# A change to a kernel

A Trainium2 kernel in raw Bass. Each change is traced through the code before it is run; then its result is given, and at the end why.

## The inputs

From the reference program:

~~~python
D_MODEL = 1024
BATCH = 1
SEQ = 256
DEPTH = 1
CONV_DIM = 512
CONV_WIDTH = 31
GLA_HEADS = 4
GLA_DK = 128
GLA_DV = 256
GLA_LOWRANK = 16
GLA_TAU = 16.0
GLA_CHUNK = 64
QK_DIM = GLA_HEADS * GLA_DK
V_DIM = GLA_HEADS * GLA_DV
N_BRANCH = 2
N_GROUPS = 4
EXPERTS_PER_GROUP = 8
N_EXPERTS = N_GROUPS * EXPERTS_PER_GROUP
TOP_K = 2
D_EXPERT = 512
EPS = 1e-6
N_MOD = 6
IN_SIZES = (2 * CONV_DIM, QK_DIM, QK_DIM, V_DIM, V_DIM, GLA_LOWRANK, N_BRANCH * D_MODEL)
IN_DIM = 2 * CONV_DIM + 2 * QK_DIM + 2 * V_DIM + GLA_LOWRANK + N_BRANCH * D_MODEL
ATTN_GROUPS = ((128, 1), (512, 4), (2048, 16))
N_ATTN_GROUPS = len(ATTN_GROUPS)
HEADS_PER_GROUP = 6
ATTN_HEADS = N_ATTN_GROUPS * HEADS_PER_GROUP
HEAD_DIM = 64
ATTN_WIDTH = ATTN_HEADS * HEAD_DIM
ATTN_OUT_WIDTH = HEADS_PER_GROUP * HEAD_DIM
REL_BUCKETS = 32
REL_MAX_DISTANCE = 2048
POOL_WINDOWS = (2, 4, 8, 16)
POOL_WIDTH = D_MODEL
POOL_GROUP = POOL_WIDTH // len(POOL_WINDOWS)
SSD_INNER = D_MODEL
SSD_HEAD_DIM = 64
def setup_inputs(seed=0):
    out = dict(first_inputs(seed))
    for name, value in second_inputs(seed + 1).items():
        if name != "x":
            out[name + "_2"] = value
    return out
def setup_inputs(seed=0):
    import zlib
    import numpy as np
    out = dict(_drawn_inputs(seed))
    spreads = {}
    factors = {'g_norm1': 3.339,
     'b_dw': 8.0,
     'g_conv_ln': 6.402,
     'b_conv_ln': 8.0,
     'b_conv_pw': 8.0,
     'b_a2': 8.0,
     'g_gla_norm': 6.684,
     'g_norm2': 2.878,
     'b_router_g': 8.0,
     'b_router_e': 8.0,
     'rel_bias_2': 7.733,
     'ln1_g_2': 3.582,
     'b_gate_2': 8.0,
     'ssd_conv_b_2': 4.74,
     'ssd_norm_w_2': 6.52,
     'ln2_g_2': 4.694,
     'ffn_conv_b_2': 4.837,
     'final_g_2': 25.873,
     'ssd_d_2': 49.206}
    for name, (base, spread) in spreads.items():
        noise = np.random.default_rng([zlib.crc32(name.encode()), seed]).standard_normal(out[name].shape)
        drawn = base * np.exp(spread * noise) if base else spread * noise
        out[name] = __import__('jax').numpy.asarray(drawn.astype(out[name].dtype))
    for name, factor in factors.items():
        out[name] = (out[name] * factor).astype(out[name].dtype)
    return out
~~~

## The kernel

This version passes the check below. Parts that the changes do not touch are left out, as marked.

~~~python
from contextlib import ExitStack
import concourse.bass as bass
from concourse import mybir
import numpy as np
F32 = mybir.dt.float32
F32R = mybir.dt.float32r
U32 = mybir.dt.uint32
ALU = mybir.AluOpType
ACT = mybir.ActivationFunctionType
AX = mybir.AxisListType.X
P = 128
S = 256
# ... lines 13 to 16 left out
SLOT = 2048
# ... lines 18 to 22 left out
IN1 = dict(a=0, gt=512, q=1024, k=1536, v=2048, r=3072, a1=4096, gates=4112)
# ... lines 24 to 42 left out
NCONST1 = spans(CONSTS1[:2])[1]
def constants():
# ... lines 45 to 67 left out
    oh = np.zeros((33, 3, 384))
    for g, (w, dil) in enumerate(((128, 1), (512, 4), (2048, 16))):
        ok = (dist >= 0) & (dist <= w) & (dist % dil == 0)
        oh[bucket[ok], g, np.arange(384)[ok]] = 1.0
# ... lines 72 to 78 left out
        self.eng, self.at, self.region, self.used = eng, at, region, False
        self.key = (eng, region)
class Landed:
    def __init__(self, sem, value):
        self.sem, self.value = sem, value
def build(nc, T, out, scratch, dbg=None):
# ... lines 85 to 93 left out
    def op(eng, fn, *waits, sem=None):
        tok = Tok(eng, len(queue[eng]), region[0])
        queue[eng].append((fn, list(flat(waits)), tok, sem))
        return tok
# ... lines 98 to 103 left out
    def end():
        lasts = [queue[e][-1][2] for e in ("tensor", "vector", "scalar", "sync")]
        landed = {}
        for fn, _, tok, sem in queue["sync"]:
            if tok.region and sem is not None:
                landed[sem] = landed.get(sem, 0) + 16
# ... lines 110 to 114 left out
    with ctx:
        sem_n = [0]
        def new_sem(name):
            sem_n[0] += 1
            return ctx.enter_context(nc.semaphore(f"{name}{sem_n[0]}"))
        ARENA = 40870
        FINE = 12288
        arena = ctx.enter_context(nc.sbuf_tensor("arena", [P, ARENA], F32))
        phase = [ExitStack()]
        def upper(name, dtype):
            phase[0].close()
            phase[0] = ExitStack()
            return phase[0].enter_context(nc.sbuf_tensor(name, [P, FINE], dtype))
# ... lines 128 to 130 left out
        done = {(e, g): new_sem("done_" + e) for e in engines for g in range(2)}
        top = [0]
        def buf(n, shape=None, at=None):
            if at is None:
                at = top[0]
                top[0] += n
            assert at + n <= ARENA, (at, n)
            v = arena[:, at:at + n]
            if shape is not None:
                names = "abcd"[:len(shape)]
                v = v.rearrange(f"p ({' '.join(names)}) -> p {' '.join(names)}", **dict(zip(names, shape)))
            return v
        def view(ap, *shape):
            names = "abcd"[:len(shape)]
            return ap.rearrange(f"p ({' '.join(names)}) -> p {' '.join(names)}", **dict(zip(names, shape)))
        def mm(o, l, r, start, stop, *w, skip=False):
            return op("tensor", lambda e: e.matmul(o, l, r, start=start, stop=stop, skip_group_check=skip), *w)
        def tp(o, i, idn, *w):
            return op("tensor", lambda e: e.transpose(o, i, idn), *w)
        def act(o, i, f, *w, bias=0.0, scale=1.0, accum=None):
            if accum is not None:
                return op("scalar", lambda e: e.activation(o, i, f, bias=bias, scale=scale, accum_out=accum), *w)
            return op("scalar", lambda e: e.activation(o, i, f, bias=bias, scale=scale), *w)
        def tt(o, a, b, f, *w, eng="vector"):
            return op(eng, lambda e: e.tensor_tensor(o, a, b, f), *w)
        def ts(o, a, s1, f1, s2, f2, *w, eng="vector"):
            if f2 is None:
                return op(eng, lambda e: e.tensor_scalar(o, a, s1, None, f1), *w)
            return op(eng, lambda e: e.tensor_scalar(o, a, s1, s2, f1, f2), *w)
        def stt(o, a, s, b, f1, f2, *w):
            return op("vector", lambda e: e.scalar_tensor_tensor(out=o, in0=a, scalar=s, in1=b, op0=f1, op1=f2), *w)
# ... lines 162 to 165 left out
        def fill(o, v, *w, eng="gpsimd"):
            return op(eng, lambda e: e.memset(o, v), *w)
        def dma(o, i, *w, eng="sync"):
            s = new_sem("d")
            op(eng, lambda e: e.dma_start(o, i), *w, sem=s)
            return Landed(s, 16)
        def run(gen, n):
            for _ in range(n):
                next(gen, None)
        def finish(gen):
            for _ in gen:
                pass
        ring = [buf(SLOT) for _ in range(NS)]
        ring_sem = [new_sem("ring") for _ in range(NS)]
# ... lines 180 to 182 left out
        def load(src, kt, n):
# ... lines 184 to 186 left out
            op("sync", lambda e: e.dma_start(dst, src), ring_free[s], sem=ring_sem[s])
            ring_use[s] += 1
            return dst, Landed(ring_sem[s], 16 * ring_use[s]), s
# ... lines 190 to 206 left out
        t_x = dma(xT, T["x"].rearrange("o (t p) d -> p (o t) d", p=P))
# ... lines 208 to 210 left out
        t_cols = dma(cols, T["cols"])
# ... lines 212 to 218 left out
        ident, ones, u128, before = (const(n) for n in ("ident", "ones", "u128", "before"))
# ... lines 220 to 222 left out
        rtab, wa2 = col("rtab", 0, 18), col("w_a2", 0, 512)
# ... lines 224 to 232 left out
        rstd = buf(256)
        aacc = buf(1024, (2, 512))
        base = top[0]
        sq = view(xT.rearrange("p a b -> p (a b)"), 8, 256)
        def project(wget, kts, rhs, m_list, evac, *deps):
            last = None
            for j0 in range(0, len(m_list), 2):
# ... lines 240 to 246 left out
                yield last
        def pieces(w, c0, n, rhs, evac, *deps, chunk=256):
            m0 = 0
            for c in range(0, n, chunk):
                k = min(chunk, n - c)
                slot, landed, s = wcols(w, c0 + c, k)
                for last in project(lambda m, kt, slot=slot, m0=m0: (slot[:, kt, (m - m0) * P:(m - m0) * P + P], landed),
                                    w.shape[0] // P, rhs, list(range(m0, m0 + k // P)), evac, *deps):
                    ring_free[s] = last
                    yield
                m0 += k // P
        def project_cols(*a, **k):
            finish(pieces(*a, **k))
# ... lines 260 to 267 left out
        def split(hi, lo, src, low, *w):
            t = act(hi, src, ACT.Copy, *w)
            return [t, tt(lo, src, hi.bitcast(F32), ALU.subtract, t, eng=low)]
        def split_x(src, k0, n, toks, at=0, low="vector"):
            for g in range(0, n, 4):
                m = min(4, n - g)
                t = split(fine["xh"][:, at + g:at + g + m, :], fine["xl"][:, at + g:at + g + m, :],
                          src[:, k0 + g:k0 + g + m, :], low, toks, xs_free)
                xs_tok[at + g:at + g + m] = [t] * m
        def split_w(slot, k0, kn, n, landed, low):
# ... lines 278 to 280 left out
            t = split(hi, lo, slot[:, k0:k0 + kn, :].rearrange("p a b -> p (a b)"), low, landed, w_free[i])
            return view(hi, kn, n), view(lo, kn, n), t, i
        def flush(left=0):
            while len(pending) > left:
                pending.pop(0)()
        def defer(f):
            pending.append(f)
            flush(NU - 1)
        def mm3(o, wh, wl, at, k, tok, first, final, free, rows=None):
            xh, xl = fine["xh"], fine["xl"]
            last = None
            for i, (w, x) in enumerate(((wh, xh), (wh, xl), (wl, xh))):
                l, r = (w[at], x[:, k, :]) if rows is None else (x[:, k, rows], w[at])
                last = mm(o, l, r, first and i == 0, final and i == 2, free, tok, xs_tok[k], skip=True)
            return last
        def pieces3(w, c0, n, evac, low=("vector",), pair=None):
            for ci, c in enumerate(range(0, n, 256)):
                width = min(256, n - c)
                slot, landed, s = wcols(w, c0 + c, width)
                bank_of = {}
                ts_ = []
                for k0 in range(0, KT, 4):
                    wh, wl, tok, wi = split_w(slot, k0, 4, width, landed, low[ci % len(low)])
                    ts_.append(tok)
                    def products(k0=k0, m0=c // P, nm=width // P, wh=wh, wl=wl, tok=tok, wi=wi, bank_of=bank_of):
                        if k0 == 0:
                            bank_of[0] = take()
                            bank_held.add(bank_of[0][0])
                        b, bank, free = bank_of[0]
                        for j in range(nm):
                            for k in range(4):
                                last = mm3(bank[:, j * 256:j * 256 + 256], wh, wl,
                                           (slice(None), k, slice(j * P, j * P + P)), k0 + k,
                                           tok, k0 + k + j == 0, k0 + k == KT - 1, free)
                        w_free[wi] = xs_free[0] = last
                        if k0:
                            bank_held.discard(b)
                        if k0 and pair is not None:
                            bank_free[b] = pair(m0, view(bank[:, :], 2, 256), last)
                        elif k0:
                            bank_free[b] = [evac(m0 + j, bank[:, j * 256:j * 256 + 256], last) for j in range(nm)]
                    defer(products)
                ring_free[s] = ts_
                yield
        def rows3(w, c0, n, evac, low=("vector",)):
            for ci, c in enumerate(range(0, n, 256)):
                slot, landed, s = wcols(w, c0 + c, 256)
                bank_of = {}
                ts_ = []
                for k0 in range(0, KT, 4):
                    wh, wl, tok, wi = split_w(slot, k0, 4, 256, landed, low[ci % len(low)])
                    ts_.append(tok)
                    def products(k0=k0, c=c, wh=wh, wl=wl, tok=tok, wi=wi, bank_of=bank_of):
                        if k0 == 0:
                            bank_of[0] = take()
                            bank_held.add(bank_of[0][0])
                        b, bank, free = bank_of[0]
                        for tc in range(2):
                            for k in range(4):
                                last = mm3(bank[:, tc * 256:tc * 256 + 256], wh, wl, (slice(None), k, slice(0, 256)),
                                           k0 + k, tok, k0 + k + tc == 0, k0 + k == KT - 1, free,
                                           rows=slice(tc * P, tc * P + P))
# ... lines 343 to 348 left out
                yield
        fine_memory("fine1")
        t_h = []
        for tc in range(2):
            for g in range(2):
                b, bank, free = take()
                for j in range(4):
                    last = tp(bank[:, j * P:j * P + P], xT[:, tc, (4 * g + j) * P:(4 * g + j + 1) * P], ident,
                              free, t_x, t_consts)
                t = copy(h[:, 4 * g:4 * g + 4, tc * P:tc * P + P], view(bank[:, :], 4, P), last)
                bank_free[b] = t
                t_h.append(t)
        t_xfree = last
        t_cact = act(cact, col("c", 0, 8), ACT.Silu, t_cols)
        mod_bank = 7
        bank_set[0] = list(range(7))
# ... lines 365 to 389 stand in the diff
                            t1 = tt(slot[:, 0, :], slot[:, 0, :], slot[:, 1, :], ALU.add, t1, eng="gpsimd")
                            t = tt(o, o, slot[:, 0, :], ALU.add, t, t1, eng="gpsimd")
                        else:
                            t = tt(o, slot[:, 0, :], slot[:, 1, :], ALU.add, t1, aacc_free[i], eng="gpsimd")
# ... lines 394 to 404 stand in the diff
                              t, bank_free[mod_bank])
                aacc_free[i] = last
            ada_last[0] = last
        def ada_out(m0, n, bias):
            t = tt(mod[:, m0:m0 + n], banks[mod_bank][:, m0:m0 + n], bias, ALU.add, ada_last[0], t_cols)
            bank_free[mod_bank] = t
            return t
        def gain(i, g, sc, t):
            return stt(am[:, 8 * i:8 * i + 8], mod[:, sc:sc + 8], 1.0, col(g, 0, 8), ALU.add, ALU.mult, t)
        def norm_rows(x, t_x, t_sq_free):
            t_sq = [act(sq[:, 0:4, :], x[:, 0:4, :], ACT.Square, t_x, t_sq_free),
                    tt(sq[:, 4:8, :], x[:, 4:8, :], x[:, 4:8, :], ALU.mult, t_x, t_sq_free)]
            b, bank, free = take()
            for k in range(KT):
# ... lines 419 to 427 stand in the diff
            for k in range(KT):
                if k % 2:
                    toks.append(act(o[:, k, :], sq[:, k, :], ACT.Identity, t_n[k // 4], t_ab, scale=scale_col(k),
                                    bias=shift_col(k) if shift_col else 0.0))
                elif shift_col:
                    toks.append(ts(o[:, k, :], sq[:, k, :], scale_col(k), ALU.mult, shift_col(k), ALU.add, t_n[k // 4], t_ab))
                else:
# ... lines 435 to 441 stand in the diff
        zp = buf(4 * 286, (4, 286))
        cacc = buf(1024, (4, 256))
        sig = buf(1024, (4, 256))
        q_at = top[0]
        q = buf(1024, (4, 256))
        kk = buf(1024, (4, 256))
        v = buf(2048, (2, 1024))
        r = u
        gates = buf(4096, (16, 256))
        bcs = buf(1024, (4, 256))
        tmpm = buf(512)
        St = buf(3072, (3, 4, 256))
        attn = buf(1024, (2, 4, 128), at=xbase)
# ... lines 455 to 509 stand in the diff
        t_a1 = copy(a1[0:16, :], bank[0:16, 0:256], last, t_a1one)
        bank_free[b] = t_a1
        lgT = view(scr[:, 2048:3072], 2, 512)
        lx = view(scr[:, 3072:4096], 2, 512)
        lps = []
        for tc in range(2):
            b, bank, free = take()
            last = mm(bank[:, :], a1[0:17, tc * P:tc * P + P], wa2[0:17, :], True, True, free, t_a1, t_cols)
            lps.append((b, bank, last))
        tl = [copy(lgT[:, tc, :], lps[tc][1][:, :], lps[tc][2], t_rep_out) for tc in range(2)]
        tl = stt(lx, lgT, -1.0, lgT, ALU.mult, ALU.max, tl)
        tl = act(lx, lx, ACT.Exp, tl, scale=-1.0)
        tl = act(lx, lx, ACT.Ln, tl, bias=1.0)
        t_lg = []
        for tc in range(2):
            b, bank, last = lps[tc]
# ... lines 526 to 531 stand in the diff
                last = mm(bank[:, tc * P:tc * P + P], lgT[:, tc, hh * P:hh * P + P], u64, True, True,
                          free, t_lg[tc], t_consts1)
# ... lines 534 to 556 stand in the diff
                t_conv[m] = ts(cacc[:, m, :], zp[:, m, 0:256], col("w_dw", m * 31), ALU.mult, col("b_dw", m), ALU.add,
                               t_z[m], t_zpad, t_cols)
            yield
            for j in range(1, 31):
                for m in range(4):
                    t_conv[m] = stt(cacc[:, m, :], zp[:, m, j:j + 256], col("w_dw", m * 31 + j), cacc[:, m, :],
                                    ALU.mult, ALU.add, t_conv[m])
# ... lines 564 to 570 stand in the diff
        def put_r(m, ps, t):
# ... lines 572 to 585 stand in the diff
        qf, kf, bf = (x.rearrange("p a b -> p (a b)") for x in (q, kk, bcs))
        t_attn = [None, None]
        t_free = [t_b]
        for li in range(7):
            if li < 6:
                m = LEVELS[li]
# ... lines 592 to 600 stand in the diff
                tb = tt(ke, kf, e2, ALU.mult, tb, t_k, t_free)
                qs, ks = view(qe, 4, 256), view(ke, 4, 256)
# ... lines 603 to 609 stand in the diff
            for tc in range(2):
                b, bank, free = take()
                for hh in range(4):
                    last = mm(bank[:, hh * P:hh * P + P], ks[:, hh, tc * P:tc * P + P], qs[:, hh, tc * P:tc * P + P],
                              True, True, free, t_in)
                t_free.append(last)
                mk = masks[:, li:li + 1, :].to_broadcast([P, 4, P])
                if li == 0:
# ... lines 618 to 626 stand in the diff
        t = act(e1, bf, ACT.Exp, t_b, t_lev)
        t_qb = tt(qb.rearrange("p a b -> p (a b)"), qf, e1, ALU.mult, t, t_q, t_lev)
        b3 = view(bf, 16, 64)
        t = tt(view(dq, 16, 64), b3, b3[:, :, 63:64].to_broadcast([P, 16, 64]), ALU.subtract, t_b, t_lev)
        t = act(e2, dq, ACT.Exp, t, t_lev, scale=-1.0)
        t_kd = tt(ke, kf, e2, ALU.mult, t, t_k, t_lev)
        dec = small[:, 0:16]
        t_dec = act(dec, b3[:, :, 63], ACT.Exp, t_b)
        dec3 = view(dec, 4, 4)
# ... lines 636 to 642 stand in the diff
            for hh in range(4):
                last = tp(bank[:, hh * P:hh * P + P], ke3[:, hh, tc * P:tc * P + P], ident, free, t_kd)
            t = act(kdT[:, tc, :, :], view(bank[:, :], 4, P), ACT.Copy, last)
            bank_free[b] = t
            t_kdT.append(t)
        t_S = []
        for c in range(3):
            tc, s0 = c // 2, 64 * (c % 2)
            row = []
            for g in range(2):
                b, bank, free = take()
                for j in range(2):
                    hh = 2 * g + j
                    last = mm(bank[:, j * 256:j * 256 + 256], kdT[s0:s0 + 64, tc, hh, :],
                              v[s0:s0 + 64, tc, hh * 256:hh * 256 + 256], True, True, free, t_kdT[tc], t_v)
                for j in range(2):
                    hh = 2 * g + j
                    ps = bank[:, j * 256:j * 256 + 256]
                    if c == 0:
                        t = copy(St[:, c, hh, :], ps, last, t_ada_free)
                    else:
                        t = stt(St[:, c, hh, :], St[:, c - 1, hh, :], dec3[:, hh, c:c + 1], ps, ALU.mult, ALU.add,
# ... lines 665 to 668 left out
        b, bank, free = take()
        for m in range(4):
            last = mm(bank[:, 0:256], ones, cacc[:, m, :], m == 0, m == 3, free, t_conv[m])
        mu = tmpm[:, 0:256]
        t = ts(mu, bank[:, 0:256], 1.0 / 512, ALU.mult, None, None, last, t_attn)
        bank_free[b] = t
        t_c = tt(cacc, cacc, mu.rearrange("p (o n) -> p o n", o=1).to_broadcast([P, 4, 256]), ALU.subtract, t, last)
        t_s2 = act(sig, cacc, ACT.Square, t_c, list(t_z.values()))
        run(filler, 2)
        b, bank, free = take()
        for m in range(4):
            last = mm(bank[:, 0:256], ones, sig[:, m, :], m == 0, m == 3, free, t_s2)
# ... lines 681 to 684 left out
        on = view(scr[:, 1024:3072], 2, 1024)
        junk = tmpm[:, 256:512]
# ... lines 687 to 689 left out
        for tc in range(2):
            for g in range(2):
                b, bank, free = take()
                for j in range(2):
                    hh = 2 * g + j
                    last = mm(bank[:, j * 256:j * 256 + 256], attn[:, tc, hh, :], v[:, tc, hh * 256:hh * 256 + 256],
                              True, False, free, t_attn[tc], t_v, skip=True)
# ... lines 697 to 701 left out
                for j in range(2):
                    i = tc * 4 + 2 * g + j
                    t_ss = act(junk, bank[:, j * 256:j * 256 + 256], ACT.Square, last, t_ss, t_attn,
                               accum=ss[:, i:i + 1])
                obanks.append((b, bank, tc, g))
        t = act(rs, ss, ACT.Sqrt, t_ss, bias=eps, scale=1.0 / 256)
        t_mu = act(mu, lnb[1][:, 0:256], ACT.Sqrt, t_ln, t_c, bias=eps, scale=1.0 / 512)
        bank_free[lnb[0]] = t_mu
        t_rs = recip(rs, rs, t)
        for b, bank, tc, g in obanks:
            for j in range(2):
                hh = 2 * g + j
                t = ts(on[:, tc, hh * 256:hh * 256 + 256], bank[:, j * 256:j * 256 + 256],
# ... lines 715 to 719 left out
        def rest_of_ada():
            yield from ada(w_ada, 5120, 1024, 40, False)
            yield from ada(T["w_ada_f"], 0, 2048, 48, False)
        mods = rest_of_ada()
        ada_slots[:] = [(0, arena[:, q_at:q_at + SLOT], [t_qb, t_kd, t_ss]), (1, v.rearrange("p a b -> p (a b)"), t_ss),
                        (2, St_flat[:, 0:SLOT], t_ss)]
        run(mods, 1)
        t = recip(mu, mu, t_mu)
        t = tt(cacc, cacc, mu.rearrange("p (o n) -> p o n", o=1).to_broadcast([P, 4, 256]), ALU.mult, t, t_s2)
        finish(filler)
        t_cs = [act(sig[:, m, :], cacc[:, m, :], ACT.Silu, t, t_ln, scale=col("g_conv_ln", m), bias=col("b_conv_ln", m))
                for m in range(4)]
        t_rr = [act(r[:, 4 * g:4 * g + 4, :], r[:, 4 * g:4 * g + 4, :], ACT.Silu, [t_r[m] for m in range(4 * g, 4 * g + 4)])
                for g in range(2)]
        t_gg = [act(gates[:, 4 * g:4 * g + 4, :], gates[:, 4 * g:4 * g + 4, :], ACT.Sigmoid,
                    [t_g[m] for m in range(4 * g, 4 * g + 4)]) for g in range(4)]
        t_og = []
        for tc in range(2):
            for g in range(2):
# ... lines 739 to 742 left out
                for j in range(4):
                    m = 4 * g + j
                    t = stt(r[:, m, tc * P:tc * P + P], bank[:, j * P:j * P + P], col("g_gla_norm", m),
# ... lines 746 to 749 left out
        def y_conv(m, ps, t):
            t_mg[m] = stt(gates[:, m, :], ps, col("b_conv_pw", m), gates[:, m, :], ALU.add, ALU.mult, t, t_gg[m // 4])
            return t_mg[m]
        project_cols(T["w_conv_pw"][0], 0, 1024, lambda k: sig[:, k, :], y_conv, t_cs, chunk=512)
        run(mods, 1)
        def y_gla(m, ps, t):
            t1 = tt(gates[:, 8 + m, :], ps, gates[:, 8 + m, :], ALU.mult, t, t_gg[2 + m // 4])
            t_mg[m] = tt(gates[:, m, :], gates[:, m, :], gates[:, 8 + m, :], ALU.add, t1, t_mg[m])
            return t1
        gla_out = pieces3(T["w_gla_o"][0], 0, 1024, y_gla)
        run(gla_out, 1)
        split_x(r, 0, 8, t_og)
        for i, _ in enumerate(gla_out):
# ... lines 763 to 776 left out
        t_h = list(t_h1.values())
# ... lines 778 to 799 left out
        b, bank, free = take()
# ... lines 801 to 863 left out
        b, bank, free = take()
# ... lines 865 to 868 left out
        last = mm(bank[:, 64:96], ones, mask[:, 1, :], False, True)
# ... lines 870 to 912 left out
        wide_sem = [new_sem("wide") for _ in range(NW)]
        wide_use = [0] * NW
        wide_n = [0]
        def load_pair(src, kts, n):
# ... lines 917 to 919 left out
            for i in range(2):
                op("sync", lambda e, i=i: e.dma_start(dst[:, i, :, :], src[:, i, :, :]), wide_free[s], sem=wide_sem[s])
            wide_use[s] += 2
            return dst, Landed(wide_sem[s], 16 * wide_use[s]), s
# ... lines 924 to 938 left out
        for pair in range(16):
            i = pair % 2
            up = []
            for wv in (w1v, w3v):
                b, bank, free = take()
                for th in range(2):
                    slot, landed, s = load_pair(wv[pair, :, :, 4 * th:4 * th + 4, :], 4, 512)
# ... lines 946 to 952 left out
            ta = act(s1, up[0][1][:, :], ACT.Silu, up[0][2], t_s1)
# ... lines 954 to 965 left out
            for th in range(2):
                slot, landed, s = load_pair(w2v[pair, :, :, 2 * th:2 * th + 2, :], 2, 1024)
# ... lines 968 to 983 left out
        kept = (list(wide_free), list(bank_free))
# ... lines 985 to 987 left out
        assert wide + 256 + 8192 <= lg_at
        hidG = buf(2048, (2, 4, 256), at=base)
        sG = buf(1024, (2, 512), at=base + 2048)
        gsem = [new_sem("general") for _ in range(NW)]
        guse = [0] * NW
        def load_general(src, kt, n):
# ... lines 994 to 996 left out
            op("sync", lambda e: e.dma_start(dst, src), wide_free[s], sem=gsem[s])
            guse[s] += 1
            return dst, Landed(gsem[s], 16 * guse[s]), s
        b, bank, free = take()
# ... lines 1001 to 1005 left out
        for e0 in range(0, NE, 2):
            b, bank, free = take()
            for j in range(2):
                last = mm(bank[:, j * 256:j * 256 + 256], ident[0:32, e0 + j:e0 + j + 1].to_broadcast([32, P]),
# ... lines 1010 to 1015 left out
        for e in range(NE):
            hb = e % 2
            wsrc = [T[n][0, e].rearrange("(t p) n -> p t n", p=P) for n in ("w1", "w3", "w2")]
# ... lines 1019 to 1022 left out
            for g in range(2):
# ... lines 1024 to 1035 left out
                ta = act(sG[:, g, :], bank1[:, :], ACT.Silu, last1, t_sG[g], t_acc)
                bank_free[b1] = ta
                hv = hidG[:, hb, 2 * g:2 * g + 2, :]
                tb = tt(hv, view(sG[:, g, :], 2, 256), view(bank3[:, :], 2, 256), ALU.mult, ta, last3, t_down[hb], t_acc)
                bank_free[b3] = tb
                t_sG[g] = tb
                t_hid.append(tt(hv, hv, combB[:, e:e + 1, :].to_broadcast([P, 2, 256]), ALU.mult, tb, t_cB[e // 2]))
# ... lines 1043 to 1052 left out
        t_h = []
        for m in range(8):
            o = banks[4 + m // 2][:, (m % 2) * 256:(m % 2) * 256 + 256]
            t = stt(h[:, m, :], o, mod[:, 40 + m:41 + m], h[:, m, :], ALU.mult, ALU.add, t_acc, t_mod2)
            t_h.append(t)
            bank_free[4 + m // 2] = t
        t_h = norm(h, t_h, t_uT, lambda k: am[:, 16 + k:17 + k], lambda k: mod[:, 48 + k:49 + k], h, t_am, t_mod2)
        bank_set[0] = list(range(8))
        t_u = norm(h, t_h, t_h, lambda k: col("ln1_g_2", k), None, u, t_cols)
        end2 = t_u + [t_acc_free]
# ... lines 1063 to 1066 left out
        w_in = T["w_in_2"][0]
        top[0] = base
        merged = u
        dtx = buf(32)
        gate_b = [buf(2048, (8, 256)) for _ in range(2)]
# ... lines 1072 to 1075 left out
        def branch_gate(i, *w):
# ... lines 1077 to 1079 left out
            return pieces3(w_in, IN2["gates"] + 1024 * i, 1024, evac)
        def gate_on(i):
            g = gate_b[i % 2]
            for n in range(2):
                t = act(g[:, 4 * n:4 * n + 4, :], g[:, 4 * n:4 * n + 4, :], ACT.Sigmoid,
                        [t_gb[i][m] for m in range(4 * n, 4 * n + 4)])
                for m in range(4 * n, 4 * n + 4):
                    t_gb[i][m] = t
        q = buf(2304, (9, 256))
        kk = buf(2304, (9, 256))
        vT = buf(2304, (2, 1152))
        toep = buf(18 * 256, (18, 256))
        scs = [buf(768) for _ in range(2)]
        pTs = [buf(768) for _ in range(2)]
        ya = buf(768, (2, 384))
# ... lines 1095 to 1102 stand in the diff
            return t_q[m]
        def put_k(m, ps, t):
            t_k[m] = copy(kk[:, m, :], ps, t, end2)
            return t_k[m]
        finish(pieces3(w_in, IN2["q"], 1152, put_q))
        finish(pieces3(w_in, IN2["k"], 1152, put_k))
        t_v = []
        t_pad = [fill(p0[:, :, 0:8], 0.0, end2)]
        t_p0, t_z = {}, {}
        def put_p(m, ps, t):
            t_p0[m] = act(p0[:, m, 8:264], ps, ACT.Copy, t, end2)
            return t_p0[m]
        def put_z(m, ps, t):
            t_z[m] = act(zs[:, m, :], ps, ACT.Copy, t, end2)
            return t_z[m]
        def put_v(c, ps, t):
            t = act(vT[:, :, c:c + 256], ps, ACT.Copy, t, end2)
            t_v.append(t)
            return t
        def fillers2():
            yield from pieces3(w_in, IN2["pool"], 1024, put_p)
            yield from pieces3(w_in, IN2["z"], 1024, put_z)
            yield from branch_gate(0, end2)
            flush()
        filler = fillers2()
        finish(rows3(w_in, IN2["v"], 1024, put_v))
        flush()
        slot, landed, s = wcols(w_in, IN2["v"] + 1024, 128)
        b, bank, free = take()
        for tc in range(2):
            for k in range(KT):
                last = mm(bank[:, tc * P:tc * P + P], u[:, k, tc * P:tc * P + P], slot[:, k, :], k == 0, k == KT - 1,
                          free, landed, t_u)
        t = act(vT[:, :, 1024:1152], view(bank[:, 0:256], 2, P), ACT.Copy, last, end2)
# ... lines 1137 to 1139 left out
        b, bank, free = take()
        for tc in range(2):
            for k in range(KT):
                last = mm(bank[:, 16 * tc:16 * tc + 16], u[:, k, tc * P:tc * P + P], wdt[:, k, :], k == 0, k == KT - 1,
                          free, t_cols, t_u)
        t_dtx = tt(view(dtx, 2, 16), view(bank[:, 0:32], 2, 16),
                   col("dt_bias", 0, 16).rearrange("p (o n) -> p o n", o=1).to_broadcast([P, 2, 16]), ALU.add, last, end2)
# ... lines 1147 to 1151 left out
        bank_set[0] = list(range(6))
        def scores(n):
# ... lines 1154 to 1157 left out
            for gs in ((0, 1), (2,)):
                b, bank, free = take()
                for g in gs:
                    hd = 6 * g + hh
                    r0 = 64 * (hd % 2)
                    last = mm(bank[:, (g % 2) * nk:(g % 2) * nk + nk], q[r0:r0 + 64, hd // 2, ic * P:ic * P + P],
                              kk[r0:r0 + 64, hd // 2, 0:nk], True, True, free, t_q[hd // 2], t_k[hd // 2])
                m = len(gs)
                t = tt(view(sc[:, gs[0] * nk:(gs[0] + m) * nk], m, nk), view(bank[:, 0:m * nk], m, nk),
                       toep4[:, gs[0]:gs[0] + m, hh, 256 - nk:256], ALU.add, last, t_toep, t_sc[i])
# ... lines 1168 to 1171 left out
            t = ts(mx, mx, -1.0, ALU.mult, None, None, t)
            return act(sc[:, 0:3 * nk], sc[:, 0:3 * nk], ACT.Exp, t, bias=mx, accum=lv)
# ... lines 1174 to 1204 left out
        for n in range(12):
            nxt = scores(n + 1) if n < 11 else None
            run(filler, 1)
# ... lines 1208 to 1252 left out
        py = p0.rearrange("p a b -> p (a b)")[:, 0:2048].rearrange("p (a b) -> p a b", a=8)
# ... lines 1254 to 1261 left out
        for g in range(4):
            src = (p1, p2)[g % 2]
# ... lines 1264 to 1276 left out
        slot, landed, s = load(T["pool_w_2"][0].rearrange("g (t p) n -> p (g t) n", p=P), 8, 256)
        t_py = []
        for g in range(4):
# ... lines 1280 to 1284 left out
            for j in range(2):
                t = act(py[:, 2 * g + j, :], bank[:, j * 256:j * 256 + 256], ACT.Copy, last, t_pd,
                        scale=col("pool_scale_2", 2 * g + j))
# ... lines 1288 to 1325 left out
        b, bank, free = take()
        last = mm(bank[:, 0:32], u128, da, True, True, free, t_da)
        last = mm(bank[:, 32:48], ones, da[:, 0:16], True, True)
# ... lines 1329 to 1346 left out
        b, bank, free = take()
# ... lines 1348 to 1360 left out
        filler = fillers3()
# ... lines 1362 to 1455 left out
        t_h = list(t_h1.values())
# ... lines 1457 to 1494 left out
        for t0 in range(0, 22, 2):
            slot, landed, s = wrows(down, t0, t0 + 2)
            at = 2 * (t0 // 2 % 4)
            t_x = split(fine["xh"][:, at:at + 2, :], fine["xl"][:, at:at + 2, :], hid[:, t0:t0 + 2, :], "vector",
# ... lines 1499 to 1514 left out
        last = xs_free[0]
        t_h = []
# ... lines 1517 to 1523 left out
        for tc in range(2):
            for g in range(2):
# ... lines 1526 to 1531 left out
                outs.append(dma(out[0, tc * P:tc * P + P, 512 * g:512 * g + 512], o, t))
        op("sync", None, outs, t_rep_out)
        def key_of(w):
            return (w.key, w.at) if isinstance(w, Tok) else (w.sem, w.value)
        def needed(eng):
            seen, outer = {}, None
            for fn, waits, tok, sem in queue[eng]:
# ... lines 1539 to 1544 left out
                yield fn, list(best.values()), tok, sem
# ... lines 1546 to 1550 left out
        plan = {e: list(needed(e)) for e in engines}
        for e in engines:
            for _, waits, _, _ in plan[e]:
# ... lines 1554 to 1556 left out
        for e in engines:
            n = [0, 0]
            for _, _, tok, _ in plan[e]:
# ... lines 1560 to 1562 left out
        def emit(eng, e):
            guard = None
            for fn, waits, tok, sem in plan[eng]:
                for w in waits:
                    if isinstance(w, Tok):
                        e.wait_ge(done[w.key], w.count)
                    else:
                        e.wait_ge(w.sem, w.value)
# ... lines 1571 to 1582 left out
                if sem is not None:
                    ins.then_inc(sem, 16)
# ... lines 1585 to 1587 left out
        def _(e):
            emit("sync", e)
        @block.gpsimd
        def _(e):
            emit("gpsimd", e)
        @block.scalar
        def _(e):
            emit("scalar", e)
        @block.vector
        def _(e):
            emit("vector", e)
        @block.tensor
        def _(e):
            emit("tensor", e)
DIRECT = ["x", "w_ada", "w_in", "w_conv_pw", "w_gla_o", "w_out", "w1", "w3", "w2", "w_ada_f", "w_in_2", "w_a_2", "pool_w_2", "w_b_2", "w_c_2", "w_o_2",
          "ffn_w_up_2", "ffn_w_down_2"]
def lay_columns(inputs):
    def fcol(v):
        return v.reshape(-1, P).T
# ... lines 1607 to 1612 left out
    def rows(v):
        return np.broadcast_to(v.reshape(1, -1), (P, v.size))
    a = {k: np.asarray(v) for k, v in inputs.items()}
    parts = {
# ... lines 1617 to 1619 left out
        "router_b": rows(np.concatenate([a["b_router_g"][0], a["b_router_e"][0]])),
        "dt_bias": rows(a["ssd_dt_bias_2"][0]), "a_log": rows(a["ssd_a_log_2"][0]),
        "eps": np.full((P, 1), 1e-6, np.float32),
        "rtab": pad(np.concatenate([a["rel_bias_2"], np.ones((1, 18), np.float32)])),
        "w_a2": pad(np.concatenate([a["w_a2"][0], a["b_a2"]])),
        "w_a1": tiles(a["w_in"][0][:, IN1["a1"]:IN1["a1"] + 16]),
# ... lines 1626 to 1628 left out
    out = []
    for name, n in COLS:
        v = parts[name] if name in parts else fcol(a[name])
        assert v.shape == (P, n), (name, v.shape)
        out.append(v)
    return np.ascontiguousarray(np.concatenate(out, 1).astype(np.float32, copy=False))
def kernel(**inputs):
    import concourse.bacc as bacc
    from concourse.bass_utils import run_bass_kernel_spmd as run
    nc = bacc.Bacc("TRN2", target_bir_lowering=False, num_devices=1)
    arrays = {n: np.ascontiguousarray(np.asarray(inputs[n])) for n in DIRECT}
    arrays["cols"] = lay_columns(inputs)
    arrays["consts"] = constants()
    T, feed = {}, {}
    for n, a in arrays.items():
# ... lines 1644 to 1650 stand in the diff
~~~

## The check

Each version is built for the chip and then run in the instruction-level simulator with its race detector on. The run must end, and the outputs must be finite and agree with the reference within bounds. A version can fail by a data race, a semaphore race, a deadlock, NaN or inf, wrong values, a read of memory that it has not written, or a refusal by the build. The simulator fills memory that was never written with NaN and refuses most reads of bytes that still belong to an earlier tile. The race detector takes semaphore waits and drains, with what follows from them, as order. Queue order serves between TensorE's matmuls and transposes, except in the row-tile case below; on another engine it does not order a compute instruction's write after an earlier compute instruction's read, whatever the distance. It also counts as data races, when nothing orders them, two engines on one PSUM bank and 32-partition quadrant, reads included; two matmuls from different row tiles of one tiling mode into one bank and quadrant; and two Pool instructions in which different Q7 cores both read or both write the same 16 partitions, the cores being counted from each operand's start partition. A wait on an engine's compute instruction covers its earlier compute instructions. Most reads of SBUF or PSUM bytes last written under another tensor's name are refused, padding included.

## Change 1, to the kernel above

~~~diff
--- before.py
+++ after.py
@@ -365,25 +365,31 @@
         aacc_free = [None, None]
         ada_n = [0]
         ada_last = [None]
-        ada_sem = [new_sem("ada") for _ in range(3)]
-        ada_use = [0] * 3
+        ada_sem = [new_sem("ada") for _ in range(4)]
+        ada_use = [0] * 4
         ada_slots = []
         def ada(w, c0, n, m0, on_vector=True):
+            landed = {}
+            def fetch(c):
+                for half in range(2):
+                    a, flat_slot, free = ada_slots.pop(0)
+                    slot = view(flat_slot, 4, 512)
+                    src = w[512 * half:512 * half + 512, c0 + c:c0 + c + 512].rearrange("(t p) n -> p t n", p=P)
+                    op("sync", lambda e, slot=slot, src=src: e.dma_start(slot, src), free, sem=ada_sem[a])
+                    ada_use[a] += 1
+                    landed[c, half] = (a, flat_slot, slot, Landed(ada_sem[a], 16 * ada_use[a]))
+            ahead = len(ada_slots) // 2
+            for c in range(0, min(n, 512 * ahead), 512):
+                fetch(c)
             for c in range(0, n, 512):
                 i = ada_n[0] % 2
                 ada_n[0] += 1
                 o = aacc[:, i, :]
                 t = None
                 for half in range(2):
-                    place = ada_slots.pop(0)
-                    a, slot, free = place
-                    slot = view(slot, 4, 512)
-                    src = w[512 * half:512 * half + 512, c0 + c:c0 + c + 512].rearrange("(t p) n -> p t n", p=P)
-                    op("sync", lambda e, slot=slot, src=src: e.dma_start(slot, src), free, sem=ada_sem[a])
-                    ada_use[a] += 1
-                    landed = Landed(ada_sem[a], 16 * ada_use[a])
+                    a, flat_slot, slot, there = landed[c, half]
                     if not on_vector:
-                        tm = [act(slot[:, k, :], slot[:, k, :], ACT.Copy, landed, t_cact,
+                        tm = [act(slot[:, k, :], slot[:, k, :], ACT.Copy, there, t_cact,
                                   scale=cact[:, 4 * half + k:4 * half + k + 1]) for k in range(4)]
                         t1 = tt(slot[:, 0:2, :], slot[:, 0:2, :], slot[:, 2:4, :], ALU.add, tm, eng="gpsimd")
                         if half:
@@ -394,11 +400,13 @@
                     for k in range(4) if on_vector else ():
                         cc = cact[:, 4 * half + k:4 * half + k + 1]
                         if t is None:
-                            t = ts(o, slot[:, k, :], cc, ALU.mult, None, None, landed, t_cact, aacc_free[i])
+                            t = ts(o, slot[:, k, :], cc, ALU.mult, None, None, there, t_cact, aacc_free[i])
                         else:
-                            t = stt(o, slot[:, k, :], cc, o, ALU.mult, ALU.add, t, landed)
-                    ada_slots.append((a, place[1], t))
+                            t = stt(o, slot[:, k, :], cc, o, ALU.mult, ALU.add, t, there)
+                    ada_slots.append((a, flat_slot, t))
                 yield
+                if c + 512 * ahead < n:
+                    fetch(c + 512 * ahead)
                 for m in range(4):
                     at = m0 + c // P + m
                     last = mm(banks[mod_bank][:, at:at + 1], aacc[:, i, m * P:m * P + P], ones[:, 0:1], True, True,
@@ -419,9 +427,12 @@
                 last = mm(bank[:, 0:256], ones, sq[:, k, :], k == 0, k == KT - 1, free, t_sq[k // 4], t_consts)
             t = act(rstd, bank[:, 0:256], ACT.Sqrt, last, bias=eps, scale=1.0 / D)
             bank_free[b] = t
+            return t, last
+        def norm_apply(x, t_x, t_rows):
+            t, last = t_rows
             t_r = recip(rstd, rstd, t)
             return [tt(sq[:, 4 * g:4 * g + 4, :], x[:, 4 * g:4 * g + 4, :],
-                       rstd.rearrange("p (o n) -> p o n", o=1).to_broadcast([P, 4, 256]), ALU.mult, t_r, last)
+                       rstd.rearrange("p (o n) -> p o n", o=1).to_broadcast([P, 4, 256]), ALU.mult, t_x, t_r, last)
                     for g in range(2)]
         def norm_scale(t_n, scale_col, shift_col, o, *t_ab):
             toks = []
@@ -435,7 +446,7 @@
                     toks.append(ts(o[:, k, :], sq[:, k, :], scale_col(k), ALU.mult, None, None, t_n[k // 4], t_ab))
             return toks
         def norm(x, t_x, t_sq_free, scale_col, shift_col, o, *t_ab):
-            return norm_scale(norm_rows(x, t_x, t_sq_free), scale_col, shift_col, o, *t_ab)
+            return norm_scale(norm_apply(x, t_x, norm_rows(x, t_x, t_sq_free)), scale_col, shift_col, o, *t_ab)
         rhs_u = lambda k: u[:, k, :]
         consts1 = buf(NCONST1)
         scr = buf(5120)
@@ -455,55 +466,60 @@
         qb = scr[:, 3072:4096].rearrange("p (a b) -> p a b", a=4)
         kdT = buf(1024, (2, 4, 128), at=xbase + 1024)
         a1 = tmpm[:, 0:256]
+        tmp2 = [tmpm, buf(512)]
         small = buf(64)
         gates_flat = gates.rearrange("p a b -> p (a b)")
         St_flat = St.rearrange("p a b c -> p (a b c)")
-        ada_slots += [(0, gates_flat[:, 0:SLOT], None), (1, gates_flat[:, SLOT:2 * SLOT], None), (2, St_flat[:, 0:SLOT], None)]
+        ada_slots += [(0, gates_flat[:, 0:SLOT], None), (1, gates_flat[:, SLOT:2 * SLOT], None), (2, St_flat[:, 0:SLOT], None),
+                      (3, arena[:, q_at:q_at + SLOT], None)]
         w_ada = T["w_ada"][0]
         mods = ada(w_ada, 0, 2048, 0)
         run(mods, 1)
         t_n = norm_rows(h, t_h, t_xfree)
+        run(mods, 1)
+        t_n = norm_apply(h, t_h, t_n)
         oh_flat = v.rearrange("p a b -> p (a b)")[:, 0:1152]
         t_consts1 = [dma(consts1, T["consts"][:, NCONST0:NCONST0 + NCONST1]),
                      dma(oh_flat, T["consts"][:, NCONST0 + NCONST1:NCONST])]
         u64 = const("u64")
         masks = view(const("masks"), 7, 128)
         oh = view(oh_flat, 3, 384)
-        rep_n = 18 * 384
-        rep_at = arena[:, base + NCONST1:base + NCONST1 + rep_n]
-        assert rep_n <= 5120 + 4 * 286 + 1024
-        rep = view(rep_at, 18, 384)
+        rep = view(scr[:, 0:1152], 3, 384)
         t_rep = []
-        for i in range(18):
-            if i in (5, 11, 17):
-                next(mods)
+        for g in range(3):
             b, bank, free = take()
-            last = mm(bank[:, 0:384], rtab[0:33, i:i + 1].to_broadcast([33, P]), oh[0:33, i // 6, :], True, True,
-                      free, t_cols, t_consts1)
-            t = act(rep[:, i, :], bank[:, 0:384], ACT.Copy, last)
+            last = mm(bank[0:6, 0:384], rtab[0:33, 6 * g:6 * g + 6], oh[0:33, g, :], True, True, free, t_cols, t_consts1)
+            t = act(rep[0:6, g, :], bank[0:6, 0:384], ACT.Copy, last)
             bank_free[b] = t
             t_rep.append(t)
+        rows = 18 * 384
+        t_row = dma(bass.AP(scratch.tensor, P * rows, [[384, 6], [6 * 384, 3], [1, 384]]), rep[0:6, :, :], t_rep, eng="scalar")
+        t_rep_out = dma(bass.AP(scratch.tensor, 0, [[rows, P], [1, rows]]),
+                        bass.AP(scratch.tensor, P * rows, [[0, P], [1, rows]]), t_row, eng="gpsimd")
+        run(mods, 2)
         finish(mods)
-        t_rep_out = dma(scratch.rearrange("(p n) -> p n", n=18 * 384), rep.rearrange("p a b -> p (a b)"), t_rep,
-                        eng="scalar")
+        w_in = T["w_in"][0]
+        t_b = []
+        t_q, t_k = {}, {}
+        def put_q(m, ps, t):
+            t_q[m] = act(q[:, m, :], ps, ACT.Copy, t, t_qk_free, scale=128.0 ** -0.5)
+            return t_q[m]
+        def put_k(m, ps, t):
+            t_k[m] = act(kk[:, m, :], ps, ACT.Copy, t, t_qk_free)
+            return t_k[m]
+        q_in = pieces3(w_in, IN1["q"], 512, put_q, ("vector", "gpsimd"))
+        run(q_in, 1)
         t_mod = ada_out(0, 16, col("b_ada", 0, 16))
         t_am = gain(0, "g_norm1", 8, t_mod)
         t_u = norm_scale(t_n, lambda k: am[:, k:k + 1], lambda k: mod[:, k:k + 1], u, t_am, t_mod)
         split_x(u, 0, 8, t_u)
+        for i, x in enumerate(ada_slots):
+            if x[0] == 3:
+                t_qk_free = x[2]
+                ada_slots[i] = (3, v.rearrange("p a b -> p (a b)"), [x[2], t_rep])
         mods = ada(w_ada, 2048, 3072, 16)
-        w_in = T["w_in"][0]
         t_a1one = fill(a1[0:17, :], 1.0)
-        t_zpad = fill(zp[:, :, 0:30], 0.0, t_rep_out)
-        t_b = []
-        t_q, t_k = {}, {}
-        def put_q(m, ps, t):
-            t_q[m] = act(q[:, m, :], ps, ACT.Copy, t, scale=128.0 ** -0.5)
-            return t_q[m]
-        def put_k(m, ps, t):
-            t_k[m] = act(kk[:, m, :], ps, ACT.Copy, t)
-            return t_k[m]
-        for _ in pieces3(w_in, IN1["q"], 512, put_q, ("gpsimd",)):
-            run(mods, 1)
+        finish(q_in)
         b, bank, free = take()
         for k in range(KT):
             last = mm(bank[0:16, 0:256], wa1[:, k, :], u[:, k, :], k == 0, k == KT - 1, free, t_cols, t_u)
@@ -526,6 +542,15 @@
             t = stt(lgT[:, tc, :], bank[:, :], 0.0, lx[:, tc, :], ALU.min, ALU.subtract, tl)
             bank_free[b] = t
             t_lg.append(t)
+        for _ in pieces3(w_in, IN1["k"], 512, put_k, ("gpsimd",)):
+            run(mods, 1)
+        t_zpad = fill(zp[:, :, 0:30], 0.0, t_rep_out)
+        t_sig = {}
+        def put_sig(m, ps, t):
+            t_sig[m] = act(sig[:, m, :], ps, ACT.Sigmoid, t)
+            return t_sig[m]
+        for i, _ in enumerate(pieces3(w_in, IN1["gt"], 512, put_sig, ("gpsimd",))):
+            run(mods, i)
         for hh in range(4):
             b, bank, free = take()
             for tc in range(2):
@@ -534,23 +559,14 @@
             t = copy(bcs[:, hh, :], bank[:, 0:256], last)
             bank_free[b] = t
             t_b.append(t)
-        for _ in pieces3(w_in, IN1["k"], 512, put_k, ("gpsimd",)):
-            pass
-        flush()
-        t_q, t_k = list(t_q.values()), list(t_k.values())
-        t_sig = {}
-        def put_sig(m, ps, t):
-            t_sig[m] = act(sig[:, m, :], ps, ACT.Sigmoid, t)
-            return t_sig[m]
-        for _ in pieces3(w_in, IN1["gt"], 512, put_sig, ("gpsimd",)):
-            run(mods, 1)
         t_z = {}
         def put_z1(m, ps, t):
             t_z[m] = tt(zp[:, m, 30:286], ps, sig[:, m, :], ALU.mult, t, t_sig[m])
             return t_z[m]
-        for _ in pieces3(w_in, IN1["a"], 512, put_z1, ("gpsimd",)):
-            pass
+        for i, _ in enumerate(pieces3(w_in, IN1["a"], 512, put_z1, ("gpsimd",))):
+            run(mods, i)
         flush()
+        t_q, t_k = list(t_q.values()), list(t_k.values())
         t_conv = [None] * 4
         def conv_taps():
             for m in range(4):
@@ -564,7 +580,7 @@
                 yield
         t_v = []
         def put_v(c, ps, t):
-            t = act(v[:, :, c:c + 256], ps, ACT.Copy, t, t_rep)
+            t = act(v[:, :, c:c + 256], ps, ACT.Copy, t, t_rep, [x[2] for x in ada_slots])
             t_v.append(t)
             return t
         t_r, t_g = {}, {}
@@ -572,14 +588,13 @@
             t_r[m] = act(r[:, m, :], ps, ACT.Copy, t)
             return t_r[m]
         def put_g(m, ps, t):
-            t_g[m] = act(gates[:, m, :], ps, ACT.Copy, t, t_ada_free)
+            t_g[m] = act(gates[:, m, :], ps, ACT.Copy, t, [x[2] for x in ada_slots])
             return t_g[m]
         def fillers():
+            yield from pieces3(w_in, IN1["r"], 1024, put_r, ("gpsimd",))
             yield from rows3(w_in, IN1["v"], 1024, put_v, ("gpsimd",))
-            yield from pieces3(w_in, IN1["r"], 1024, put_r, ("gpsimd",))
             yield from pieces3(w_in, IN1["gates"], 2048, put_g, ("gpsimd",))
             flush()
-        t_ada_free = [x[2] for x in ada_slots]
         filler = fillers()
         taps = conv_taps()
         dq, e1, e2, qe, ke = (scr[:, 1024 * i:1024 * i + 1024] for i in range(5))
@@ -592,9 +607,9 @@
                 n = 1024 // (2 * m)
                 b3 = view(bf, n, 2 * m)
                 t = tt(view(dq, n, 2 * m), b3, b3[:, :, m - 1:m].to_broadcast([P, n, 2 * m]), ALU.subtract, t_b, t_free)
-                ta = ts(e1, dq, 0.0, ALU.min, None, None, t, t_free)
-                tb = ts(e2, dq, 0.0, ALU.max, None, None, t, t_free)
-                ta = act(e1, e1, ACT.Exp, ta)
+                ta = act(e1, dq, ACT.Relu, t, t_free, scale=-1.0)
+                tb = act(e2, dq, ACT.Relu, t, t_free)
+                ta = act(e1, e1, ACT.Exp, ta, scale=-1.0)
                 tb = act(e2, e2, ACT.Exp, tb, scale=-1.0)
                 run(taps, 5)
                 ta = tt(qe, qf, e1, ALU.mult, ta, t_q, t_free)
@@ -603,7 +618,7 @@
                 t_in = [ta, tb]
             else:
                 qs, ks, t_in = q, kk, [t_q, t_k]
-            run(filler, 2)
+            run(filler, 2 if li else 3)
             if li < 2:
                 run(mods, 1)
             t_free = []
@@ -618,9 +633,9 @@
                     t = tt(attn[:, tc, :, :], view(bank[:, :], 4, P), mk, ALU.mult, last, t_consts1)
                     bank_free[b] = t
                 else:
-                    t = tt(view(tmpm, 4, P), view(bank[:, :], 4, P), mk, ALU.mult, last, t_attn)
+                    t = tt(view(tmp2[tc], 4, P), view(bank[:, :], 4, P), mk, ALU.mult, last, t_attn[tc])
                     bank_free[b] = t
-                    t = tt(attn[:, tc, :, :], attn[:, tc, :, :], view(tmpm, 4, P), ALU.add, t)
+                    t = tt(attn[:, tc, :, :], attn[:, tc, :, :], view(tmp2[tc], 4, P), ALU.add, t, eng="gpsimd")
                 t_attn[tc] = t
         t_lev = t_free
         finish(taps)
@@ -636,7 +651,7 @@
         ke3 = view(ke, 4, 256)
         run(filler, 2)
         finish(mods)
-        t_ada_free += [x[2] for x in ada_slots]
+        t_ada_free = [x[2] for x in ada_slots]
         t_kdT = []
         for tc in range(2):
             b, bank, free = take()
@@ -1095,8 +1110,7 @@
         yaF = q[:, 0:3, :]
         sm = buf(64)
         toep4 = toep.rearrange("p (g h) n -> p g h n", g=3)
-        skew = 18 * 384 - 1
-        t_toep = dma(toep, bass.AP(scratch.tensor, 127, [[skew, P], [384, 18], [1, 256]]), t_rep_out, end2)
+        t_toep = dma(toep, bass.AP(scratch.tensor, 127, [[rows - 1, P], [384, 18], [1, 256]]), t_rep_out, end2)
         t_q, t_k = {}, {}
         def put_q(m, ps, t):
             t_q[m] = act(q[:, m, :], ps, ACT.Copy, t, end2, scale=0.125)
@@ -1644,7 +1658,7 @@
         feed["in_" + n] = a
         T[n] = nc.dram_tensor("in_" + n, a.shape, F32, kind="ExternalInput").ap()
     out = nc.dram_tensor("out_0", (1, S, D), F32, kind="ExternalOutput").ap()
-    scratch = nc.dram_tensor("scratch", (P * 18 * 384,), F32, kind="Internal").ap()
+    scratch = nc.dram_tensor("scratch", ((P + 1) * 18 * 384,), F32, kind="Internal").ap()
     build(nc, T, out, scratch)
     res = run(nc, [feed], core_ids=[0])
     return res.results[0]["out_0"]
~~~

### Trace

1. Hunks, in order.
   - `ada`: a fourth semaphore, a `fetch` that runs `ahead` chunks early, and `there` replacing `landed`.
   - `norm_rows` is cut into `norm_rows` and `norm_apply`.
   - `tmp2` adds 512 words. Slot 3 lies over `q`/`kk`, then over `v`.
   - `rep` shrinks to `scr[:, 0:1152]`, six partitions. One DMA goes to `scratch[P*rows:]`, then a gpsimd DMA replicates it.
   - `q_in` starts before `split_x`. The k, gt and bcs work moves, and the `mods` runs are redistributed.
   - `put_v` and `put_g` read `ada_slots` when called; the filler order becomes r, v, gates.
   - e1/e2 come from Relu on ScalarE, and the attn add moves to gpsimd with two temporaries.
   - `toep` uses `rows - 1`; `scratch` grows to `(P + 1) * 18 * 384`.

2. First `ada`: n=2048 and four slots, so `ahead` = 2. The first `next` fetches c=0 (slots 0,1) and c=512 (2,3), leaving the list empty. Chunk 0 appends 0 and 1 and yields; the resume fetches c=1024 into 0,1. Chunk 512 returns 2,3, and c=1536 takes them. At c=1024, 1024+1024 is not below 2048, so no pop hits an empty list. Semaphore values are 16, then 32 on each slot; the second DMA waits on `t`, a vector token whose chain waited for 16. One semaphore serves one in-flight slot, as the Trainium skill's DMA page asks. Runs 1+1+2 consume the four chunks, and `finish` emits the last columns.

3. Third use: three slots, `ahead` = 1. Fetch 0 takes 0,1; chunk 0 returns them, giving [2,0,1]; fetch(512) takes 2,0; the end is [1,2,0]. The next generator takes 1,2. Every `free` travels with its tuple, so this holds.

4. Does the split norm lose an order? `norm_apply` overwrites `sq` while PE reads it earlier; the tt waits `last`, `t_r` and `t_x`. The interposed `run(mods, 1)` touches `aacc`, bank 7 and the slots, not `rstd` or `sq`. Calls of `norm_rows` in unprinted lines cannot be checked.

5. Rep: `bank[0:6, 0:384]` is `rtab[0:33, 6g:6g+6]` (33x6) against `oh[0:33, g, :]`, giving row h of group g on partition h. The store pattern `[[384, 6], [6 * 384, 3], [1, 384]]` puts (h,g) at (6g+h)*384, which matches `[384, 18]` in `toep`. The copies cover all 6912 words of row P before `t_rep_out` reads them, because it waits `t_row`. Destination rows 0..127 do not overlap the source row, and the size 129*6912 contains both. Partition p of `toep` starts at 127+p*6911, so it reads row p at column 127-p: the old skew.

6. `scr[:, 0:1152]` is read by the scalar DMA. The next writers are dq and e1 at li=0. The lgT copy waits `t_rep_out`, which follows `t_row`; lgT leads to `t_lg`, the u64 products and `t_b`, and dq waits `t_b`. Ordered.

7. Could the early `run(q_in, 1)` emit products before `xh` is written? One chunk defers two products, and `defer` flushes down to NU-1. NU itself is not printed. FINE is 12288 words; xh and xl take 4096, and a hi/lo weight pair takes 2048, so four pairs fit. The unchanged code calls `run(gla_out, 1)` before `split_x(r, 0, 8, t_og)` after a flush and would use stale splits with NU below 3, so a passing base implies NU of at least 3. Both products therefore stay pending past `split_x(u...)`, and `xs_tok` is read when they run. `t_qk_free` is also assigned before any `put_q` executes.

8. Slot 3 over q/kk: its last user is chunk 1536 half 1. `t_qk_free = x[2]` is that vector token, and `put_q` and `put_k` wait on it. Slot 3 over v: `oh` is read by PE, each `t_rep` act follows its matmul, and the fetch waits `[x[2], t_rep]`.

9. Is `put_v` ever called with slot 3 missing from `ada_slots`? Second `ada`: six chunks. The k loop runs two, gt runs 0 then 1, a runs 0 then 1: four. Chunk 5 (slots 2,3) is fetched in the run at li=0 and consumed in the run at li=1. Fillers: li=0 issues r0,r1,r2; li=1 issues r3 and v0, before that run. v0 defers two products, and with NU at least 3 both remain pending, so `put_v` is first called at li=2 or later. All four tuples are then in the list, `put_v` waits for slot 3's token, and `put_g` comes later still. The margin depends on the deferral; rows3's closing lines are unprinted.

10. `put_r` now comes first, into `u`. Direct readers of u are the wa1 matmuls and the splits; `put_r` waits a later PE token, which covers wa1, and the products waited on `xs_tok`. v and gates read xh/xl. Good.

11. Relu: e1 = relu(-dq), then Exp with scale -1 gives exp(min(dq,0)); e2 is unchanged in value. dq is now read by ScalarE. The next vector write of dq waits `t_free`, whose matmuls waited ta and tb, which waited the Exps issued after both Relus. After li=6 the tokens are later PE ones, so li=5 is covered.

12. Attn: VectorE writes `tmp2[tc]`, gpsimd reads it and adds; the next li waits `t_attn[tc]`, that gpsimd add. Operands are all SBUF, legal for gpsimd, and start at one partition, so each core stays on its own 16. `mu` and `junk` over `tmpm` both wait `t_attn`, and the attn matmuls wait `t_attn[tc]`.

13. zp, sig and cacc no longer lie under `rep`, so the removed waits have no object. `t_zpad` still precedes the taps. `t_sig[m]` exists before `put_z1` because products leave in order. `t_q` becomes a list only after `flush`. `t_ada_free` is set after `finish(mods)`, before its St use.

14. Space: 512 more words in a phase whose total cannot be formed, since cols, NS and NCONST1 are hidden. The second half's printed buffers from the same base already sum to 19552 words before p0 and zs, at least 4000 more if these are separate, against about 21700 plus NCONST1 here. No overflow is shown.

15. Deadlock: each wait names an operation created earlier, on in-order queues, so no cycle arises; the gpsimd DMA only delays its queue.

16. No fault was found. The riskiest access is the second `ada` DMA into `v` against `put_v`, closed by `[x[2] for x in ada_slots]` read after the sixth run, given the deferral. Remaining doubt is in unprinted lines and arena space. The forecast is a pass.

Verdict before the run: it passes the check (chance of passing: 80 in 100).

### Result

The version passed the check.

## Why change 1 passed

A near version read memory that it had not written, or went out of bounds:

~~~text
RuntimeError: Attempt to read data for sbuf tensor arena (id: 6) accessed memory that's uninitialized
~~~

From that version to this one:

~~~diff
--- before.py
+++ after.py
@@ -376,5 +376,5 @@
                     slot = view(flat_slot, 4, 512)
                     src = w[512 * half:512 * half + 512, c0 + c:c0 + c + 512].rearrange("(t p) n -> p t n", p=P)
-                    op("sync", lambda e: e.dma_start(slot, src), free, sem=ada_sem[a])
+                    op("sync", lambda e, slot=slot, src=src: e.dma_start(slot, src), free, sem=ada_sem[a])
                     ada_use[a] += 1
                     landed[c, half] = (a, flat_slot, slot, Landed(ada_sem[a], 16 * ada_use[a]))
~~~

The place most easily broken is the deferred DMA in `fetch`. `op` only queues the function; `emit` runs later, after the Python loops have ended. The passing line binds `slot=slot, src=src` when the lambda is made, so each half loads its own slot.

The near version has `lambda e: e.dma_start(slot, src)`. Both lambdas of one `fetch` call share that call's variables, which hold the values of `half` 1 when `emit` runs. Both DMAs then fill the second slot, and the first gets none. `sem=ada_sem[a]` and `free` were evaluated at once, so the first slot's semaphore still reaches 16 and the wait on `there` is met. `ts(o, slot[:, k, :], ...)` then reads bytes of `arena` that nothing wrote. The message says exactly "uninitialized" for `arena`; it names no slot, but slot 0 at the first chunk, over `gates_flat[:, 0:SLOT]`, is likely. The deciding rule is Python's late binding, read from the code. The kernel before the change had the same default arguments on its own `dma_start` line.

The rest of the pipeline also holds: with four slots `ahead` is 2, and every slot's token returns to the list before the next `fetch` pops it.

On a chip. No chip run of this version is shown, and a pass in the simulator leaves that open.

The trace in hindsight. The forecast was right. Step 2 decided most of it: no pop hits an empty list and each slot's semaphore serves one load at a time. It treated each queued DMA as carrying its own slot without testing how the lambda binds, which is the risk the near version shows.

Step 13 is false in "zp, sig and cacc no longer lie under `rep`": the old `rep` covered 6912 words, while `sig` began at 5120 + 1144 + 1024 = 7288, so only `zp` and part of `cacc` lay under it. Its "removed waits" are not in the diff either: `t_zpad` keeps its wait on `t_rep_out`, and the waits of `put_sig`, `put_z1` and the taps are unchanged.

Steps 7 and 9 rested on the unprinted NU, inferred as at least 3, and step 14 on an unformed arena total; the pass settles that the arena fits and that the deferral did no visible harm.

To carry over. When a load is moved into a helper that queues lambdas in a loop, check that every loop variable used at emit time is bound as a default argument; the semaphore, evaluated at once, can signal for a slot that no DMA wrote.
